# A change to a kernel

A Trainium2 kernel in raw Bass. Each change is traced through the code before it is run; then its result is given, and at the end why.

## The inputs

From the reference program:

~~~python
D_MODEL = 1024
BATCH = 1
SEQ = 1024
DEPTH = 1
DEC_BATCH = 8
DEC_SEQ = 1
PAST_LEN = 8192
PAGE_SIZE = 128
MIX_WIDTH = D_MODEL
SB_WIDTH = MIX_WIDTH // 2
SSM_WIDTH = MIX_WIDTH - SB_WIDTH
SB_HEAD_DIM = 64
SB_HEADS = SB_WIDTH // SB_HEAD_DIM
SB_BIAS_INIT = -8.0
SSM_GROUP = 16
SSM_GROUPS = SSM_WIDTH // SSM_GROUP
SSM_STATE = 64
D_FF = 2816
N_MEM = 256
X_HEADS = 4
X_HEAD_DIM = D_MODEL // X_HEADS
Q_BLOCK = 128
EPS = 1e-6
DT_MIN = 0.001
DT_MAX = 0.1
A_RE_CLIP = -1e-4
kernel_name = 'hymba_stickbreak_s5_macaron_step'
F32 = jnp.float32
~~~

The reference program's inputs, by name, type and shape:

~~~text
x_prompt: float32 [1, 1024, 1024]
x_sample: float32 [8, 1, 1024]
cache_k: float32 [1, 640, 128, 8, 64]
cache_v: float32 [1, 640, 128, 8, 64]
state_ssm_re: float32 [1, 8, 32, 64]
state_ssm_im: float32 [1, 8, 32, 64]
cache_mem_k: float32 [1, 8, 256, 4, 256]
cache_mem_v: float32 [1, 8, 256, 4, 256]
page_table: int32 [8, 64]
mem_prompt: float32 [1, 256, 1024]
g_ffn1: float32 [1, 1024]
w_ffn1_gate: float32 [1, 1024, 2816]
w_ffn1_up: float32 [1, 1024, 2816]
w_ffn1_down: float32 [1, 2816, 1024]
g_mix: float32 [1, 1024]
w_in: float32 [1, 1024, 2048]
sb_bias: float32 [1, 8]
ssm_a_re: float32 [1, 32, 64]
ssm_a_im: float32 [1, 32, 64]
ssm_log_dt: float32 [1, 32]
ssm_b_re: float32 [1, 32, 64, 16]
ssm_b_im: float32 [1, 32, 64, 16]
ssm_c_re: float32 [1, 32, 16, 64]
ssm_c_im: float32 [1, 32, 16, 64]
ssm_d: float32 [1, 512]
w_glu: float32 [1, 512, 512]
b_glu: float32 [1, 512]
g_sb_out: float32 [1, 512]
g_ssm_out: float32 [1, 512]
w_out: float32 [1, 1024, 1024]
g_xattn: float32 [1, 1024]
g_mem: float32 [1, 1024]
w_xq: float32 [1, 1024, 1024]
w_xk: float32 [1, 1024, 1024]
w_xv: float32 [1, 1024, 1024]
w_xo: float32 [1, 1024, 1024]
g_ffn2: float32 [1, 1024]
w_ffn2_gate: float32 [1, 1024, 2816]
w_ffn2_up: float32 [1, 1024, 2816]
w_ffn2_down: float32 [1, 2816, 1024]
g_final: float32 [1024]
~~~

## The kernel

This version passes the check below. Parts that the changes do not touch are left out, as marked.

~~~python
import math
from contextlib import ExitStack
import concourse.bass as bass
from concourse import mybir
from concourse.alu_op_type import AluOpType as ALU
F32 = mybir.dt.float32
F32R = mybir.dt.float32r
I32 = mybir.dt.int32
ACT = mybir.ActivationFunctionType
AX = mybir.AxisListType
ds = bass.ds
P = 128
EPS = 1e-6
KD = 8
NP = 1024
NS = 8
NT = NP + NS
D = 1024
# ... lines 19 to 34 left out
    def load(self, eng, n, c, src, shape=None):
# ... lines 36 to 40 left out
    def hi(self, act, n, c, turn, free=None, used=None):
# ... lines 42 to 66 left out
class Norm:
    def __init__(self, k, name, tiles, src, blocks, gain, hi, lo, square, tmp, root, aux, banks, first=None):
        self.first = first or (lambda t: 0)
        self.k, self.tiles, self.src, self.blocks, self.gain = k, tiles, src, blocks, gain
# ... lines 71 to 73 left out
    def act(self, act):
# ... lines 75 to 84 left out
        for t in range(len(self.tiles) + 1):
            if t < len(self.tiles):
# ... lines 87 to 94 left out
                act.activation(self.aux[:, 0, 0:n], self.k.ps[self.banks[t]][:, 0:n], ACT.Copy, scale=1.0 / (B * P),
                               bias=EPS).then_inc(self.rooted, 1)
# ... lines 97 to 143 left out
class Project:
    def __init__(self, k, name, count, src, hi, lo, tiles, banks, blocks=KD):
        self.k, self.count, self.src, self.hi_, self.lo_ = k, count, src, hi, lo
# ... lines 147 to 151 left out
    def bank(self, c, t):
# ... lines 153 to 159 left out
    def act(self, act, drain=None, ahead=True):
# ... lines 161 to 163 left out
        def step(n, c, turn):
            self.half = turn - 1
            if drain:
                for t, (t0, size) in enumerate(self.tiles):
                    act.wait_ge(self.summed, n * T + (t + 1 + W_RING * T))
                    drain(n, c, t, t0, size, self.bank(c, t))
            if not isinstance(n, int) or n + 3 < self.count:
                hi(n + 3, (c + 3) % 6, turn + ((c + 3) // 2 - c // 2))
# ... lines 172 to 180 left out
    def dve(self, v, drain=None, ahead=True):
        T = len(self.tiles)
        def step(n, c, turn):
            if drain:
                for t, (t0, size) in enumerate(self.tiles):
                    v.wait_ge(self.summed, n * T + (t + 1 + W_RING * T))
                    drain(n, c, t, t0, size, self.bank(c, t))
            if not isinstance(n, int) or n + 3 < self.count:
                self.w.lo(v, n + 3, (c + 3) % 6)
# ... lines 190 to 192 left out
    def pe(self, pe):
        T = len(self.tiles)
        pe.sem_inc(self.summed, W_RING * T)
        def step(n, c, turn):
            self.w.ready(pe, n)
            for t, (t0, size) in enumerate(self.tiles):
                pe.wait_ge(self.drained, n * T + (t + 1))
                for k in range(self.blocks):
                    i = three_passes(pe, self.k.ps[self.bank(c, t)][:, 0:size],
                                     self.k.whi[c % 3][:, k * P:(k + 1) * P], self.k.wlo[c % 3][:, k * P:(k + 1) * P],
                                     self.hi_[:, k, t0:t0 + size], self.lo_[:, k, t0:t0 + size], k == 0,
                                     k == self.blocks - 1)
                i.then_inc(self.summed, 1)
        each_unit(pe, self.count, step)
class Decode:
    PAGES = 64
    KC = 2
# ... lines 210 to 213 left out
        self.keys = a["cache_k"].rearrange("g p n -> p g n")
        self.values = a["cache_v"].rearrange("g p n -> p g n")
# ... lines 216 to 225 left out
        self.bias = k.at(f"{name}_bias", [P, NS])
        self.pages = k.at(f"{name}_pages", [1, NS * self.PAGES], I32)
        self.tables_in = k.sem(f"{name}_tables_in")
        self.consts = k.sem(f"{name}_consts")
# ... lines 230 to 235 left out
        self.kept = k.sem(f"{name}_kept")
        self.softplus_done = k.sem(f"{name}_softplus")
        self.sums = k.sem(f"{name}_sums")
        self.later = k.sem(f"{name}_later")
        self.logw = k.sem(f"{name}_logw")
        self.weighted = k.sem(f"{name}_w_done")
# ... lines 242 to 262 left out
        pool.affine_select(out=self.tri[:, :], in_=self.tri[:, :], compare_op=ALU.is_ge, fill=0.0, base=0,
                           pattern=[[-1, P]], channel_multiplier=1).then_inc(self.consts, 1)
        pool.affine_select(out=self.mask[:, :], in_=self.mask[:, :], compare_op=ALU.is_ge, fill=0.0, base=0,
                           pattern=[[1, 512]], channel_multiplier=-64).then_inc(self.consts, 1)
        pool.wait_ge(self.consts, 4)
        pool.affine_select(out=self.mask[:, :], in_=self.mask[:, :], compare_op=ALU.is_ge, fill=0.0, base=63,
                           pattern=[[-1, 512]], channel_multiplier=64).then_inc(self.consts, 1)
# ... lines 270 to 276 left out
    def score(self, v, b, c):
        r = c % self.KR
        keys = self.kt[:, r].rearrange("p (a n) -> p a n", a=self.KC)
# ... lines 280 to 298 left out
    def later_pages(self, v, b):
        v.wait_ge(self.sums, b * 2 + 2)
        last = 8 * (self.PAGES - 1)
# ... lines 302 to 332 left out
    def page_sums(self, pe, b):
# ... lines 334 to 336 left out
        pe.wait_ge(self.consts, 5)
        pe.matmul(self.k.ps[7][:, :], self.k.ones[:, :], self.e[:, :], start=True, stop=True).then_inc(self.sums, 1)
        pe.matmul(self.k.ps[6][:, :], self.tri[:, :], self.e[:, :], start=True, stop=True).then_inc(self.sums, 1)
    def weigh(self, pe, b, part):
        if part == 0:
            pe.wait_ge(self.weighted, b + 2)
        for j in range(8):
            g = part * 8 + j
            pe.wait_ge(self.v_in[j], b * 128 + (part + 1) * 16)
            pe.matmul(self.k.ps[6][0:NS, :], self.w[:, g * 8:(g + 1) * 8], self.vt[:, j], start=g == 0,
                      stop=g == self.PAGES - 1).then_inc(self.v_used, 1)
# ... lines 348 to 353 left out
class Kernel:
# ... lines 355 to 359 left out
    def sem(self, name):
        return self.nc.alloc_semaphore(name=name)
    def at(self, name, shape, dt=F32):
        size = 4
        for n in shape[1:]:
            size *= n
        t = self.nc.alloc_sbuf_tensor_at(name, shape, dt, offset=self.cursor)
        self.cursor += (size + 31) // 32 * 32
        return t
    def persistent(self):
# ... lines 370 to 376 left out
        self.ident = self.at("ident", [P, P])
# ... lines 378 to 381 left out
        self.psum = self.ctx.enter_context(nc.psum_tensor("banks", [P, 8 * 512], F32))
        self.ps = [self.psum[:, b * 512:(b + 1) * 512] for b in range(8)]
# ... lines 384 to 388 left out
    def samples_ahead(self):
        nc, a, o, ps = self.nc, self.a, self.o, self.ps
# ... lines 391 to 415 left out
        consts = self.sem("a_consts")
# ... lines 417 to 435 left out
        stores = self.sem("a_stores")
# ... lines 437 to 440 left out
        with nc.Block() as block:
            @block.sync
            def _(sp):
# ... lines 444 to 458 left out
                sp.dma_start(o["k_sample"], proj[:, 512:1024]).then_inc(stores, 16)
                sp.dma_start(o["v_sample"], proj[:, 1024:1536]).then_inc(stores, 16)
                sp.dma_start(self.qs_dram, proj[:, 0:512]).then_inc(stores, 16)
                sp.dma_start(self.us_dram, proj[:, 1536:2048]).then_inc(stores, 16)
                sp.wait_ge(stores, 64)
            @block.gpsimd
            def _(pool):
                pool.memset(self.ones[:, :], 1.0).then_inc(consts, 1)
                pool.memset(self.ident[:, :], 0.0).then_inc(consts, 1)
                pool.wait_ge(consts, 2)
                pool.affine_select(out=self.ident[:, :], in_=self.ident[:, :], compare_op=ALU.not_equal,
                                   fill=1.0, base=0, pattern=[[-1, P]], channel_multiplier=1).then_inc(consts, 1)
# ... lines 471 to 480 left out
            def _(act):
# ... lines 482 to 492 left out
                def turn_prompt(tb):
                    act.wait_ge(xt_ps, 2 * tb + 1)
                    act.activation(self.xT[:, 0:4, tb * P:(tb + 1) * P],
                                   ps[4][:, :].rearrange("p (k m) -> p k m", k=4), ACT.Copy).then_inc(xt_sb, 1)
# ... lines 497 to 505 left out
                for c in range(8):
                    act.wait_ge(used, IN0 + c + 1)
                    act.activation(proj[:, c * CH:(c + 1) * CH], ps[c % 4][0:NS, 0:CH], ACT.Copy).then_inc(in_sb, 1)
            @block.vector
            def _(dve_):
# ... lines 511 to 533 left out
                for half in range(2):
                    v.wait_ge(used, IN0)
                    v.scalar_tensor_tensor(out=x1[:, half * 512:(half + 1) * 512], in0=ps[4 + half][0:NS, :], scalar=0.5,
                                           in1=xs[:, half * 512:(half + 1) * 512], op0=ALU.mult,
                                           op1=ALU.add).then_inc(x1_done, 1)
                normalise(x1[:, :], 1, 6)
                v.wait_ge(xsT_ps, 1)
                v.tensor_copy(self.xT[:, :, NP:NT], ps[7][:, 0:KD * NS].rearrange("p (k m) -> p k m", k=KD)).then_inc(dve, 1)
            @block.tensor
            def _(pe):
                pe.wait_ge(consts, 3)
                def turn(src, bank, m, count):
                    for k in range(count):
                        i = pe.transpose(ps[bank][:, k * m:(k + 1) * m], src[:, k * P:(k + 1) * P], self.ident[0:m, 0:m])
                    return i
# ... lines 549 to 595 left out
    def ffn(self, name, tiles, gate, up, down, gain, decode=False):
        nc, a, ps = self.nc, self.a, self.ps
# ... lines 598 to 610 left out
        GATE = list(range(T))
        UP = list(range(T, 2 * T))
# ... lines 613 to 646 left out
        with nc.Block() as block:
            @block.sync
            def _(sp):
                def body(i, K, V, last):
# ... lines 651 to 661 left out
                    nxt = i + 1
# ... lines 663 to 680 left out
            def _(pool):
                pool.sem_inc(added, DR)
                def body(i, K, V, last):
# ... lines 684 to 688 left out
                    for m in range(TILES_DOWN):
# ... lines 690 to 695 left out
                        pool.tensor_tensor(x, x, dt_[:, m % DR, 0:n], ALU.add).then_inc(added, 1)
# ... lines 697 to 700 left out
            def _(act):
                act.sem_inc(silu, T)
                act.sem_inc(drained, 2)
                if decode:
                    act.sem_inc(d.weighted, 1)
# ... lines 706 to 714 left out
                def g_his(i, f):
                    for t, (t0, n) in enumerate(tiles):
                        act.wait_ge(g_done, i * (2 * T) + (f * T + t + 1 + T))
                        act.wait_ge(down_ps, i * TILES_DOWN + 1)
                        act.activation(ghi[:, f, t0:t0 + n], gt[:, t, 0:n], ACT.Copy).then_inc(g_hi, 1)
                def body(i, K, V, last):
# ... lines 721 to 734 left out
                    for m in range(TILES_DOWN):
# ... lines 736 to 738 left out
                        act.activation(dt_[:, m % DR, 0:n], ps[DOWN[m % 2]][:, 0:n], ACT.Copy,
                                       scale=0.5).then_inc(drained, 1)
# ... lines 741 to 746 left out
            def _(v):
# ... lines 748 to 757 left out
                def gs(i, f):
# ... lines 759 to 763 left out
                    for t, (t0, n) in enumerate(tiles):
                        v.wait_ge(g_hi, i * (2 * T) + (f * T + t + 1))
                        v.tensor_tensor(glo[:, f, t0:t0 + n], gt[:, t, 0:n], ghi[:, f, t0:t0 + n].bitcast(F32),
                                        ALU.subtract).then_inc(g_lo, 1)
                def body(i, K, V, last):
# ... lines 769 to 793 left out
                    if not last:
# ... lines 795 to 798 left out
                    if not last:
# ... lines 800 to 802 left out
            def _(pe):
# ... lines 804 to 808 left out
                def unit(i, c):
                    f, is_up = divmod(c, 2)
                    w.ready(pe, i * 6 + c)
                    for t, (t0, n) in enumerate(tiles):
                        pe.wait_ge(g_done if is_up else silu, i * (2 * T) + (f * T + t + 1))
                        bank = (UP if is_up else GATE)[t]
                        for k in range(KD):
                            last = three_passes(pe, ps[bank][:, 0:n], self.whi[c % 3][:, k * P:(k + 1) * P],
                                                self.wlo[c % 3][:, k * P:(k + 1) * P], hhi[:, k, t0:t0 + n],
                                                hlo[:, k, t0:t0 + n], k == 0, k == KD - 1)
                        last.then_inc(up_ps if is_up else gate_ps, 1)
                        yield
                def body(i, K, V, last):
                    parts = iter(range(8))
                    def cache_values():
                        if V:
                            d.weigh(pe, i - 1, next(parts))
# ... lines 826 to 836 left out
                    for m in range(TILES_DOWN):
                        t, k = divmod(m, KD)
# ... lines 839 to 852 left out
    def project_in(self):
        nc, a = self.nc, self.a
        self.cursor = self.arena
        self.qkvu = self.at("qkvu", [P, 16, NP])
        self.after_qkvu = self.cursor
        hhi = self.at("in_hhi", [P, KD, NP], F32R)
        hlo = self.at("in_hlo", [P, KD, NP], F32R)
# ... lines 860 to 864 left out
                       hhi, hlo, PROMPT_TILES, [0, 1, 2, 3])
        with nc.Block() as block:
            @block.sync
            def _(sp):
                proj.sp(sp)
            @block.scalar
            def _(act):
                proj.credits_drain(act)
                norm.act(act)
                def drain(n, c, t, t0, size, bank):
                    act.activation(self.qkvu[:, ds(n, 1), t0:t0 + size],
                                   self.ps[bank][:, 0:size].rearrange("p (a n) -> p a n", a=1), ACT.Copy).then_inc(proj.drained, 1)
                proj.act(act, drain)
            @block.vector
            def _(v):
                proj.credits_dve(v)
                norm.dve(v)
                proj.dve(v)
            @block.tensor
            def _(pe):
                norm.pe(pe)
                norm.ready(pe)
                proj.pe(pe)
    def attention(self):
# ... lines 889 to 1100 stand in the diff
        XW, SW = P + 40, P + 1
        place = self.place
        gt = [place(f"s_gt{i}", [P, T, L, C], 8 * i) for i in range(2)]
        tmp = [place(f"s_tmp{i}", [P, 2304], 16 + 9 * i) for i in range(2)]
        braw = [place(f"s_b{i}", [P, T, C], 34 + i) for i in range(2)]
        craw = [place(f"s_c{i}", [P, T, C], 36 + i) for i in range(2)]
        crow = [place(f"s_crow{i}", [P, 2, P], 38 + i) for i in range(2)]
        dbc = place("s_dbc", [C, G, C], 45)
        kg = place("s_kg", [C, G, P], 48)
        ck = [place(f"s_ck{i}", [P, T, L + 1, C], 81 + 9 * i) for i in range(2)]
        gm = [place(f"s_gm{i}", [P, T, P], 99 + 8 * i) for i in range(2)]
        toep = place("s_toep", [P, G, P], 115)
        bb = [place(f"s_bb{i}", [P, T, C], 131 + i) for i in range(2)]
        sm = place("s_small", [P, 26, T], 133)
        smi = place("s_small_int", [P, T], 134.7, I32)
        pw = place("s_pw", [P, 2, L + 1, T], 134.8)
        rows = place("s_rows", [P, 4, P], 136)
        s0 = place("s_s0", [P, 2, NS, T], 138)
        sn = place("s_sn", [P, 4, NS, T], 139)
        U = place("s_U", [P, G, L, C], 99)
        Us = place("s_Us", [40, G, L, C], 115)
        X = place("s_X", [P, G, XW], 0, ring=True)
        t = [place(f"s_t{i}", [P, T * P], 8 * i) for i in range(4)]
        rot = [place(f"s_rot{i}", [P, T, P], 48 + 8 * i) for i in range(2)]
        half = [place(f"s_half{i}", [P, T * P // 2], 16 + 4 * i) for i in range(2)]
        S = [place("s_S0", [P, T, SW], 32), place("s_S1", [P, T, SW], 22, ring=True)]
# ... lines 1127 to 1137 left out
        names = ("rows_in", "dt_in", "b_in", "c_in", "d_in", "u_in", "toep_in", "cleared", "quad", "taken", "v", "act",
                 "kg_added", "ystores", "split_hi", "split_lo", "gated")
        q = {n: self.sem(f"s_{n}") for n in names}
        groups_of = lambda i: slice(i // 2 * 8 + i % 2, i // 2 * 8 + 8, 2)
        quads, kinds = 0, {}
        for kind, n in (("rows", 1), ("U", 8), ("C", 1), ("X", 11), ("kernel", 8), ("G", 8), ("gsum", 16), ("final", 1), ("y", 8),
# ... lines 1144 to 1146 left out
        with nc.Block() as block:
            @block.sync
            def _(sp):
                for j, src in enumerate(("state_ssm_re", "state_ssm_im")):
                    sp.dma_start(rows[:, j], a[src].rearrange("b g p -> (b g p)").rearrange("(r x) -> r x", x=P)).then_inc(q["rows_in"], 16)
                for j, src in enumerate(("ssm_a_re", "ssm_a_im")):
                    sp.dma_start(rows[0:T, 2 + j], a[src].rearrange("g p -> (g p)").rearrange("(r x) -> r x", x=P)).then_inc(q["rows_in"], 16)
# ... lines 1154 to 1159 left out
                for j, src in enumerate(("ssm_b_re", "ssm_b_im")):
                    for e in range(2):
                        sp.dma_start(braw[j][e * 64:(e + 1) * 64], a[src].rearrange("(t e) p c -> e p t c", e=2)[e]).then_inc(q["b_in"], 16)
                for j, src in enumerate(("ssm_c_re", "ssm_c_im")):
                    for t_ in range(T):
                        sp.dma_start(crow[j][(t_ % 8) * C:(t_ % 8 + 1) * C, t_ // 8].rearrange("p (e x) -> p e x", e=2),
                                     a[src].rearrange("(t e) c p -> t c e p", e=2)[t_]).then_inc(q["c_in"], 16)
# ... lines 1167 to 1172 left out
                sp.wait_ge(q["taken"], kinds["final"] + 1)
                for j, dst in enumerate(("ssm_re_prompt", "ssm_im_prompt")):
                    sp.dma_start(o[dst].rearrange("g p -> (g p)").rearrange("(r x) -> r x", x=P), srows[0:T, j]).then_inc(q["ystores"], 16)
                for j, dst in enumerate(("ssm_re_sample", "ssm_im_sample")):
                    sp.dma_start(o[dst].rearrange("b (t x) -> (b t) x", x=P), srows[:, 2 + j]).then_inc(q["ystores"], 16)
                sp.wait_ge(q["taken"], kinds["turn"])
# ... lines 1179 to 1181 left out
            def _(pool):
                pool.memset(Us[:, :, :], 0.0).then_inc(q["cleared"], 1)
                pool.wait_ge(q["taken"], kinds["kernel"])
                pool.memset(toep[:, :, :], 0.0).then_inc(q["cleared"], 1)
            @block.scalar
            def _(act):
                glu.credits_drain(act)
                def take(kind, i, out, in_, func=ACT.Copy, last=True, **kw):
                    act.wait_ge(q["quad"], kinds[kind] + i + 1)
                    ins = act.activation(out, in_, func, **kw)
                    if last:
                        ins.then_inc(q["taken"], 1)
                def bank(kind, i):
                    return ps[(kinds[kind] + i) % 4]
                b0 = bank("rows", 0)
                take("rows", 0, s0[:, 0].rearrange("p b t -> p (b t)"), b0[:, 0:P], last=False)
                take("rows", 0, s0[:, 1].rearrange("p b t -> p (b t)"), b0[:, P:2 * P], last=False)
                take("rows", 0, sm[:, 1:3].rearrange("p i t -> p (i t)"), b0[:, 2 * P:2 * P + 2 * T])
                act.wait_ge(q["dt_in"], 32)
                act.activation(sm[:, 0], sm[:, 0], ACT.Exp).then_inc(q["act"], 1)
                act.wait_ge(q["v"], 2)
                act.activation(sm[:, 3], sm[:, 4], ACT.Exp).then_inc(q["act"], 1)
                act.wait_ge(q["v"], self.ssm_angle)
                act.activation(sm[:, 8:10], sm[:, 6:8], ACT.Sin).then_inc(q["act"], 1)
                for i in range(8):
                    take("U", i, U[:, :, i], bank("U", i).rearrange("p (g c) -> p g c", c=C))
                b1 = bank("C", 0)
                take("C", 0, craw[0][:, :, :].rearrange("p t c -> p (t c)"), b1[:, 0:256], last=False)
                take("C", 0, craw[1][:, :, :].rearrange("p t c -> p (t c)"), b1[:, 256:512])
                for i in range(11):
                    n = min(3, G - 3 * i)
                    take("X", i, X[:, 3 * i:3 * i + n].rearrange("p g n -> p (g n)"), bank("X", i)[:, 0:n * XW])
                for i in range(8):
                    take("kernel", i, kg[:, groups_of(i)], bank("kernel", i)[0:C, :].rearrange("p (g n) -> p g n", g=4))
                for i in range(8):
                    take("G", i, gm[i // 4][:, 4 * (i % 4):4 * (i % 4) + 4].rearrange("p t n -> p (t n)"), bank("G", i))
                for i in range(16):
                    b = bank("gsum", i)[:, 0:2 * XW].rearrange("p (i n) -> p i n", i=2)
                    for j in range(2):
                        take("gsum", i, S[j][:, i, 1:SW], b[:, j, 0:P], last=False)
                    take("gsum", i, gsm[:, :, i], b[:, :, XW - NS:XW])
                take("final", 0, srows[0:T, 0:2].rearrange("p i x -> p (i x)"), bank("final", 0)[0:T, 0:2 * P], last=False)
# ... lines 1224 to 1233 left out
                act.wait_ge(q["taken"], kinds["turn"] + 9)
                act.wait_ge(q["ystores"], 64)
                act.activation(ghi[:, :, :], gT[:, :, :], ACT.Copy).then_inc(q["split_hi"], 1)
                glu.act_ahead(act)
                def gate(n, c, tt, t0, size, bank_):
# ... lines 1239 to 1241 left out
                    act.activation(sig[:, m % 2, 0:size], ps[bank_][:, 0:size], ACT.Sigmoid,
                                   bias=self.b_glu[:, n:n + 1]).then_inc(glu.drained, 1)
                glu.act(act, gate, ahead=False)
            @block.vector
            def _(v):
                glu.credits_dve(v)
                n_v = [0]
                def step(ins):
                    n_v[0] += 1
                    ins.then_inc(q["v"], 1)
                    v.wait_ge(q["v"], n_v[0])
# ... lines 1253 to 1268 left out
                v.wait_ge(q["taken"], 1)
# ... lines 1270 to 1313 left out
                v.wait_ge(q["taken"], kinds["C"] + 1)
# ... lines 1315 to 1323 left out
                v.wait_ge(q["taken"], kinds["G"])
                v.tensor_tensor(kg[:, :, 0:C], kg[:, :, 0:C], dbc[:, :, :], ALU.add).then_inc(q["kg_added"], 2)
# ... lines 1326 to 1343 left out
                while n < P:
# ... lines 1345 to 1349 left out
                    if n < P:
                        nxt, spare = spare[0], spare[::-1]
# ... lines 1352 to 1357 left out
                v.wait_ge(q["taken"], kinds["gsum"] + 16)
# ... lines 1359 to 1384 left out
                v.tensor_tensor(glo[:, :, :], gT[:, :, :], ghi[:, :, :].bitcast(F32), ALU.subtract).then_inc(q["split_lo"], 1)
# ... lines 1386 to 1393 left out
            def _(pe):
                def quad(kind, i):
                    n = kinds[kind] + i
                    if n >= 4:
                        pe.wait_ge(q["taken"], n - 3)
                    return ps[n % 4]
                def done(ins):
# ... lines 1401 to 1418 left out
                pe.wait_ge(q["taken"], kinds["C"])
# ... lines 1420 to 1442 left out
                pe.wait_ge(q["taken"], kinds["gsum"])
# ... lines 1444 to 1475 left out
                pe.wait_ge(q["taken"], kinds["turn"])
# ... lines 1477 to 1485 left out
                pe.wait_ge(q["taken"], kinds["turn"] + 9)
                pe.wait_ge(q["split_lo"], 1)
                glu.pe(pe)
    def place(self, name, shape, kb, dt=F32, ring=False):
        off = (self.ring_start if ring else self.arena) + int(kb * 1024) // 32 * 32
        size = 4
        for n in shape[1:]:
            size *= n
        assert off + size <= (self.ring_end if ring else self.nc.sbuf_usable_end), name
        return self.nc.alloc_sbuf_tensor_at(name, shape, dt, offset=off)
    def memory(self):
        nc, a, o, ps = self.nc, self.a, self.o, self.ps
        NM = 256
        place = self.place
        rows = place("m_rows", [P, 2, D], 0)
# ... lines 1501 to 1514 left out
        rows_in, mT_ps, mT_sb, turned, out_sb, stores = (
            self.sem(f"m_{n}") for n in ("rows_in", "T_ps", "T_sb", "turned", "out_sb", "stores"))
        with nc.Block() as block:
            @block.sync
            def _(sp):
                sp.dma_start(rows[:, :, :], a["mem_prompt"].rearrange("(b p) n -> p b n", p=P)).then_inc(rows_in, 16)
                proj.sp(sp)
                for j, (name, src) in enumerate((("mem_k_prompt", mk), ("mem_v_prompt", self.mv))):
                    sp.wait_ge(out_sb, 4 * j + 4)
                    sp.dma_start(o[name].rearrange("(b p) n -> p b n", p=P), src[:, :, :]).then_inc(stores, 16)
                sp.wait_ge(stores, 32)
            @block.scalar
            def _(act):
                proj.credits_drain(act)
                proj.act_ahead(act)
                for i in range(4):
                    act.wait_ge(mT_ps, i + 1)
                    act.activation(mT[:, 2 * i:2 * i + 2].rearrange("p k n -> p (k n)"), ps[4 + i], ACT.Copy).then_inc(mT_sb, 1)
                act.wait_ge(mT_sb, 4)
                norm.act(act)
                def drain(n, c, t, t0, size, bank):
                    dst = (self.mkT, mvT)[c % 2]
                    act.activation(dst[:, ds(proj.half, 1), :], ps[bank][:, 0:size].rearrange("p (a n) -> p a n", a=1),
                                   ACT.Copy).then_inc(proj.drained, 1)
                proj.act(act, drain, ahead=False)
                for i in range(8):
                    act.wait_ge(turned, i + 1)
                    j, b, half = i // 4, i // 2 % 2, i % 2
                    act.activation((mk, self.mv)[j][:, b, half * 512:(half + 1) * 512], ps[4 + i % 4], ACT.Copy).then_inc(out_sb, 1)
# ... lines 1544 to 1550 left out
            def _(pe):
# ... lines 1552 to 1562 left out
                for i in range(8):
                    j, b, half = i // 4, i // 2 % 2, i % 2
                    if i >= 4:
                        pe.wait_ge(out_sb, i - 3)
# ... lines 1567 to 1569 left out
                    ins.then_inc(turned, 1)
    def add_product(self, name, weight, hi, lo, norm=None, before=None):
# ... lines 1572 to 1574 left out
        with nc.Block() as block:
# ... lines 1576 to 1587 left out
            def _(v):
# ... lines 1589 to 1593 left out
                def add(n, c, t, t0, size, bank):
                    x = self.xT[:, ds(n, 1), t0:t0 + size]
                    v.tensor_tensor(x, x, self.ps[bank][:, 0:size].rearrange("p (a n) -> p a n", a=1), ALU.add).then_inc(proj.drained, 1)
# ... lines 1597 to 1603 left out
    def mix(self):
        place = self.place
# ... lines 1606 to 1612 left out
        norm = Norm(self, "mix_n", ALL_TILES * 2, lambda k, t0, n: (self.oT, self.ossm)[k // 4][:, k % 4, t0:t0 + n], 4,
                    lambda k: self.gains[:, 6, k:k + 1], hi, lo, square, tmp, root, aux, [0, 1, 2, 3, 4, 5],
                    first=lambda t: 4 * (t // 3))
        def join(act):
            act.activation(self.oT[:, :, NP:NT], self.osT[:, :, :], ACT.Copy).then_inc(joined, 1)
            act.wait_ge(joined, 1)
        self.add_product("mix", "w_out", hi, lo, norm, join)
    def cross_queries(self):
        nc, a, place = self.nc, self.a, self.place
# ... lines 1622 to 1632 left out
        with nc.Block() as block:
# ... lines 1634 to 1637 left out
            def _(act):
# ... lines 1639 to 1641 left out
                def drain(n, c, t, t0, size, bank):
                    act.activation(self.qT[:, ds(n, 1), t0:t0 + size],
                                   self.ps[bank][:, 0:size].rearrange("p (a n) -> p a n", a=1), ACT.Copy).then_inc(proj.drained, 1)
# ... lines 1645 to 1656 left out
    def cross(self):
        nc, a, ps, place = self.nc, self.a, self.ps, self.place
# ... lines 1659 to 1670 left out
        qb = place("c_qb", [P, 2, D], 129.5)
# ... lines 1672 to 1679 left out
        with nc.Block() as block:
            @block.sync
            def _(sp):
                def load(n):
# ... lines 1684 to 1688 left out
                    src = a["cache_mem_k" if n < NS else "cache_mem_v"][n % NS].rearrange("(b p) n -> p b n", p=P)
# ... lines 1690 to 1751 left out
                v.tensor_reduce(sel[:, :], self.ident[0:32, 0:32].rearrange("p (h b) -> p b h", b=NS), AX.X, ALU.add).then_inc(q["kept"], 1)
# ... lines 1753 to 1787 left out
                v.tensor_tensor(masked[:, :], self.psum[0:32, 1024:2048], mask[:, :], ALU.mult).then_inc(q["kept"], 1)
# ... lines 1789 to 1846 left out
    def finish(self):
        nc, o, ps, place = self.nc, self.o, self.ps, self.place
# ... lines 1849 to 1853 left out
        rows = place("y_rows", [P, 4, D], 50)
        norm = Norm(self, "y_n", ALL_TILES, lambda k, t0, n: self.xT[:, k, t0:t0 + n], KD,
                    lambda k: self.gains[:, 5, k:k + 1], yT, None, square, tmp, root, aux, [0, 1, 2])
        turned, rows_sb = self.sem("y_turned"), self.sem("y_rows_sb")
# ... lines 1858 to 1934 left out
    for name, shape, _ in _OUTS:
# ... lines 1936 to 1939 left out
~~~

## The check

Each version is built for the chip and then run in the instruction-level simulator with its race detector on. The run must end, and the outputs must be finite and agree with the reference within bounds. A version can fail by a data race, a semaphore race, a deadlock, NaN or inf, wrong values, a read of memory that it has not written, or a refusal by the build. The simulator fills memory that was never written with NaN and refuses most reads of bytes that still belong to an earlier tile.

## Change 1, to the kernel above

~~~diff
--- before.py
+++ after.py
@@ -889,212 +889,191 @@
         nc, a, o, ps = self.nc, self.a, self.o, self.ps
         self.cursor = self.after_qkvu
         self.oT = self.at("oT", [P, 4, NT])
-        ktm, vtm = (self.at(f"at_{n}", [P, 8, P]) for n in ("k_rows", "v_rows"))
-        SLOTS = 4
-        z = self.at("at_z", [P, SLOTS, NP])
-        w = self.at("at_w", [P, SLOTS, NP])
-        e = self.place("at_e", [P, SLOTS, NP], 0, ring=True)
-        wT = self.at("at_wT", [P, 2, NP])
+        PAIRS, BLOCKS, HALF = 4, 8, 512
+        STEPS = PAIRS * BLOCKS
+        SLOTS = 3
+        EDGE = NP
+        keep = self.place("at_keep", [P, SLOTS, 2, NP + 4], 0, ring=True)
+        w = self.at("at_w", [P, SLOTS, 2, NP])
+        wT = self.at("at_wT", [P, 2, 2, NP])
+        ktm, vtm = (self.at(f"at_{n}", [P, 2, 8, P]) for n in ("k_rows", "v_rows"))
         bias = self.at("at_bias", [P, 8])
-        later = self.place("at_later", [P, P], 16, ring=True)
-        PAIRS = 4
-        UNITS = 16
-        BEHIND = 2
-        keys = lambda u: (u % 8 + 1) * P
+        minus = self.at("at_minus", [P, 8])
+        hide = self.place("at_hide", [P, P], 25, ring=True)
+        later = self.place("at_later", [P, P], 26, dt=F32R, ring=True)
+        one = self.place("at_one", [P, P], 27, dt=F32R, ring=True)
         MASKED = -1e30
-        LARGEST = 1e38
-        names = ("bias_in", "consts", "rows_ps", "k_rows", "v_rows", "stores", "z_ps", "z_sb", "exped",
-                 "cut", "logged", "soft", "scanned", "subtracted", "weighted", "turned", "wT", "pv", "out_sb")
+        names = ("bias_in", "signed", "consts", "edges", "z_ps", "kept", "chance", "scanned", "weighted", "turned", "taken",
+                 "k_rows", "v_rows", "stores", "pv", "out_sb")
         S = {n: self.sem(f"at_{n}") for n in names}
-        def behind(j, p):
-            if p >= BEHIND:
-                return j, 2 * (p - BEHIND)
-            return (j - 1, UNITS + 2 * (p - BEHIND)) if j else (None, None)
+        def chunks(s):
+            n = (s % BLOCKS + 1) * P
+            return [(n0, min(n, n0 + HALF)) for n0 in range(0, n, HALF)]
+        first_chunk = [0]
+        for s in range(STEPS):
+            first_chunk.append(first_chunk[-1] + len(chunks(s)))
+        items = []
+        for i in range(STEPS + 2):
+            if i < STEPS and i % BLOCKS == 0:
+                items += [("rows", i // BLOCKS, which, half) for which in range(2) for half in range(2)]
+            if 1 <= i <= STEPS:
+                items += [("turn", i - 1, h, c) for c in range(len(chunks(i - 1))) for h in range(2)]
+        number = {item: n for n, item in enumerate(items)}
+        of_rows = lambda j: [("rows", j, which, half) for which in range(2) for half in range(2)]
+        of_step = lambda s: [("turn", s, h, c) for c in range(len(chunks(s))) for h in range(2)]
         with nc.Block() as block:
             @block.sync
             def _(sp):
                 sp.dma_start(bias[:, :], a["sb_bias"].rearrange("(a n) -> a n", a=1).to_broadcast([P, 8])).then_inc(S["bias_in"], 16)
                 for j in range(PAIRS):
-                    for name, src, done in (("k_prompt", ktm, "k_rows"), ("v_prompt", vtm, "v_rows")):
+                    for name, rows, done in (("k_prompt", ktm, "k_rows"), ("v_prompt", vtm, "v_rows")):
                         sp.wait_ge(S[done], j * 2 + 2)
-                        sp.dma_start(o[name].rearrange("(b p) n -> p b n", p=P)[:, :, j * P:(j + 1) * P], src[:, :, :]).then_inc(S["stores"], 16)
+                        sp.dma_start(o[name].rearrange("(b p) n -> p b n", p=P)[:, :, j * P:(j + 1) * P], rows[:, j % 2]).then_inc(S["stores"], 16)
                 sp.wait_ge(S["stores"], PAIRS * 2 * 16)
             @block.gpsimd
             def _(pool):
-                pool.memset(later[:, :], 0.0).then_inc(S["consts"], 1)
+                pool.memset(hide[:, :], 0.0).then_inc(S["consts"], 1)
                 pool.wait_ge(S["consts"], 1)
-                pool.affine_select(out=later[:, :], in_=later[:, :], compare_op=ALU.is_gt, fill=MASKED, base=0,
+                pool.affine_select(out=hide[:, :], in_=hide[:, :], compare_op=ALU.is_gt, fill=MASKED, base=0,
                                    pattern=[[-1, P]], channel_multiplier=1).then_inc(S["consts"], 1)
+                pool.memset(keep[:, :, :, EDGE:EDGE + 4], 1.0).then_inc(S["edges"], 1)
             @block.scalar
             def _(act):
-                act.preload_act_table_set("natural_log_exp_and_others")
+                act.wait_ge(S["consts"], 2)
+                act.activation(later[:, :], hide[:, :], ACT.Copy).then_inc(S["consts"], 1)
+                act.activation(one[:, :], self.ident[:, :], ACT.Copy).then_inc(S["consts"], 1)
                 act.wait_ge(S["bias_in"], 16)
-                def exp(j, u):
-                    n, m = keys(u), j * UNITS + u
-                    b = 2 * j + u // 8
-                    act.wait_ge(S["z_ps"], m + 1)
-                    if m >= SLOTS:
-                        act.wait_ge(S["scanned"], m - SLOTS + 1)
-                        act.wait_ge(S["subtracted"], m - SLOTS + 1)
-                    scores = self.psum[:, (u % 2) * 1024:(u % 2) * 1024 + n]
-                    act.activation(e[:, u % SLOTS, 0:n], scores, ACT.Exp, bias=bias[:, b:b + 1], scale=0.125).then_inc(S["exped"], 1)
-                    act.activation(z[:, u % SLOTS, 0:n], scores, ACT.Identity, bias=bias[:, b:b + 1], scale=0.125).then_inc(S["z_sb"], 1)
-                def log(j, u):
-                    n, m = keys(u), j * UNITS + u
-                    act.wait_ge(S["cut"], m + 1)
-                    act.activation(e[:, u % SLOTS, 0:n], e[:, u % SLOTS, 0:n], ACT.Ln, bias=1.0).then_inc(S["logged"], 1)
-                def weigh(j, u):
-                    n, m = keys(u), j * UNITS + u
-                    act.wait_ge(S["subtracted"], m + 1)
-                    act.activation(w[:, u % SLOTS, 0:n], w[:, u % SLOTS, 0:n], ACT.Exp).then_inc(S["weighted"], 1)
-                def take(j, u):
-                    n, m = keys(u), j * UNITS + u
-                    act.wait_ge(S["turned"], m + 1)
-                    if m >= 2:
-                        act.wait_ge(S["pv"], m - 1)
-                    act.activation(wT[:, u % 2, 0:n], self.psum[:, 4 * 512:4 * 512 + n], ACT.Copy).then_inc(S["wT"], 1)
-                def out(j):
-                    act.wait_ge(S["pv"], j * UNITS + UNITS)
-                    act.activation(self.oT[:, j, 0:NP], self.psum[:, 6 * 512:8 * 512], ACT.Copy).then_inc(S["out_sb"], 1)
-                def rows(j):
-                    act.wait_ge(S["rows_ps"], j * 4 + 2)
-                    if j:
-                        act.wait_ge(S["stores"], j * 32)
-                    for half in range(2):
-                        act.activation(ktm[:, 4 * half:4 * half + 4], ps[4 + half].rearrange("p (b n) -> p b n", b=4),
-                                       ACT.Copy).then_inc(S["k_rows"], 1)
-                for j in range(PAIRS):
-                    for p in range(UNITS // 2):
-                        exp(j, 2 * p)
-                        exp(j, 2 * p + 1)
-                        if p == BEHIND:
-                            if j:
-                                out(j - 1)
-                            rows(j)
-                        of, first = behind(j, p)
-                        if of is not None:
-                            weigh(of, first)
-                            weigh(of, first + 1)
-                        log(j, 2 * p)
-                        log(j, 2 * p + 1)
-                        if of is not None:
-                            take(of, first)
-                            take(of, first + 1)
-                for p in range(BEHIND):
-                    first = UNITS + 2 * (p - BEHIND)
-                    weigh(PAIRS - 1, first)
-                    weigh(PAIRS - 1, first + 1)
-                    take(PAIRS - 1, first)
-                    take(PAIRS - 1, first + 1)
-                out(PAIRS - 1)
+                act.activation(minus[:, :], bias[:, :], ACT.Copy, scale=-1.0).then_inc(S["signed"], 1)
+                act.wait_ge(S["signed"], 1)
+                def odds(s):
+                    j, t, off = s // BLOCKS, s % SLOTS, NP - chunks(s)[-1][1]
+                    for c, (n0, n1) in enumerate(chunks(s)):
+                        m = first_chunk[s] + c
+                        act.wait_ge(S["z_ps"], m + 1)
+                        if s >= SLOTS:
+                            act.wait_ge(S["weighted"], 2 * (s - SLOTS) + 2)
+                        for h in range(2):
+                            act.activation(keep[:, t, h, off + n0:off + n1], ps[2 * (m % 2) + h][:, 0:n1 - n0], ACT.Sigmoid,
+                                           bias=minus[:, 2 * j + h:2 * j + h + 1], scale=-0.125).then_inc(S["kept"], 1)
+                        if s >= SLOTS:
+                            act.wait_ge(S["turned"], number[of_step(s - SLOTS)[-1]] + 1)
+                        for h in range(2):
+                            act.activation(w[:, t, h, n0:n1], ps[2 * (m % 2) + h][:, 0:n1 - n0], ACT.Sigmoid,
+                                           bias=bias[:, 2 * j + h:2 * j + h + 1], scale=0.125).then_inc(S["chance"], 1)
+                def take(item):
+                    n = number[item]
+                    act.wait_ge(S["turned"], n + 1)
+                    if item[0] == "rows":
+                        _, j, which, half = item
+                        if j >= 2:
+                            act.wait_ge(S["stores"], (j - 2) * 32 + 32)
+                            if which:
+                                act.wait_ge(S["pv"], (j - 1) * BLOCKS)
+                        rows = (ktm, vtm)[which]
+                        ins = act.activation(rows[:, j % 2, 4 * half:4 * half + 4],
+                                             ps[4 + n % 2].rearrange("p (b n) -> p b n", b=4), ACT.Copy)
+                        ins.then_inc(S["v_rows" if which else "k_rows"], 1)
+                    else:
+                        _, s, h, c = item
+                        n0, n1 = chunks(s)[c]
+                        if s >= 2:
+                            act.wait_ge(S["pv"], s - 1)
+                        act.activation(wT[:, s % 2, h, n0:n1], ps[4 + n % 2][:, 0:n1 - n0], ACT.Copy).then_inc(S["taken"], 1)
+                def out(s):
+                    j, half = s // BLOCKS, s % BLOCKS // 4
+                    act.wait_ge(S["pv"], s + 1)
+                    act.activation(self.oT[:, j, half * HALF:(half + 1) * HALF], ps[6 + half], ACT.Copy).then_inc(S["out_sb"], 1)
+                for i in range(STEPS + 3):
+                    if i < STEPS:
+                        if i % BLOCKS == 0:
+                            for item in of_rows(i // BLOCKS):
+                                take(item)
+                        odds(i)
+                    if 1 <= i <= STEPS:
+                        for item in of_step(i - 1):
+                            take(item)
+                    if i >= 3 and (i - 3) % 4 == 3:
+                        out(i - 3)
             @block.vector
             def _(v):
-                def cut(j, u):
-                    n, m = keys(u), j * UNITS + u
-                    v.wait_ge(S["exped"], m + 1)
-                    v.tensor_scalar(e[:, u % SLOTS, 0:n], e[:, u % SLOTS, 0:n], LARGEST, None, ALU.min).then_inc(S["cut"], 1)
-                def scan(j, u):
-                    n, t, m = keys(u), u % SLOTS, j * UNITS + u
-                    v.wait_ge(S["logged"], m + 1)
-                    v.wait_ge(S["z_sb"], m + 1)
-                    v.tensor_tensor(e[:, t, 0:n], e[:, t, 0:n], z[:, t, 0:n], ALU.max).then_inc(S["soft"], 1)
-                    v.wait_ge(S["soft"], m + 1)
-                    if m >= SLOTS:
-                        v.wait_ge(S["turned"], m - SLOTS + 1)
-                    back = e[:, t, n - 1::-1]
-                    v.tensor_tensor_scan(w[:, t, n - 1::-1], back, back, 0.0, ALU.add, ALU.max).then_inc(S["scanned"], 1)
-                    v.wait_ge(S["scanned"], m + 1)
-                    v.tensor_tensor(w[:, t, 0:n], z[:, t, 0:n], w[:, t, 0:n], ALU.subtract).then_inc(S["subtracted"], 1)
-                def rows(j):
-                    v.wait_ge(S["rows_ps"], j * 4 + 4)
-                    if j:
-                        v.wait_ge(S["stores"], j * 32)
-                        v.wait_ge(S["pv"], j * UNITS)
-                    for half in range(2):
-                        v.tensor_copy(vtm[:, 4 * half:4 * half + 4], ps[6 + half].rearrange("p (b n) -> p b n", b=4)).then_inc(S["v_rows"], 1)
-                def step(j, p):
-                    if p < UNITS // 2 and j < PAIRS:
-                        cut(j, 2 * p)
-                        cut(j, 2 * p + 1)
-                        if p == BEHIND:
-                            rows(j)
-                    of, first = (j, 2 * (p - 1)) if p else (j - 1, UNITS - 2)
-                    if of >= 0:
-                        scan(of, first)
-                        scan(of, first + 1)
-                for j in range(PAIRS):
-                    for p in range(UNITS // 2):
-                        step(j, p)
-                step(PAIRS, 0)
+                v.wait_ge(S["edges"], 1)
+                for s in range(STEPS):
+                    t, n = s % SLOTS, chunks(s)[-1][1]
+                    m = first_chunk[s + 1]
+                    for h in range(2):
+                        v.wait_ge(S["kept"], 2 * m - 1 + h)
+                        back = keep[:, t, h, NP - 1:(NP - n - 1 if n < NP else None):-1]
+                        v.tensor_tensor_scan(back, back, back, 1.0, ALU.mult, ALU.min).then_inc(S["scanned"], 1)
+                    for h in range(2):
+                        v.wait_ge(S["chance"], 2 * m - 1 + h)
+                        v.wait_ge(S["scanned"], 2 * s + h + 1)
+                        v.tensor_tensor(w[:, t, h, 0:n], w[:, t, h, 0:n], keep[:, t, h, NP - n + 1:NP + 1],
+                                        ALU.mult).then_inc(S["weighted"], 1)
             @block.tensor
             def _(pe):
-                def scores(j, u):
-                    h, qb, m = u // 8, u % 8, j * UNITS + u
-                    n = keys(u)
-                    rows = slice(h * 64, h * 64 + 64)
-                    if m >= 2:
-                        pe.wait_ge(S["z_sb"], m - 1)
-                    base = (u % 2) * 1024
-                    for n0 in range(0, n, 512):
-                        n1 = min(n, n0 + 512)
-                        pe.matmul(self.psum[:, base + n0:base + n1], self.qkvu[rows, j, qb * P:(qb + 1) * P],
-                                  self.qkvu[rows, 4 + j, n0:n1], start=True, stop=n1 < n)
-                    i = pe.matmul(self.psum[:, base + n - P:base + n], self.ident[:, :], later[:, :], start=False, stop=True)
-                    i.then_inc(S["z_ps"], 1)
-                def turn(j, u):
-                    m = j * UNITS + u
-                    pe.wait_ge(S["weighted"], m + 1)
-                    if m:
-                        pe.wait_ge(S["wT"], m)
-                    for kb in range(u % 8 + 1):
-                        i = pe.transpose(self.psum[:, 2048 + kb * P:2048 + (kb + 1) * P], w[:, u % SLOTS, kb * P:(kb + 1) * P],
-                                         self.ident[:, :])
+                def scores(s):
+                    j, qb = s // BLOCKS, s % BLOCKS
+                    for c, (n0, n1) in enumerate(chunks(s)):
+                        m = first_chunk[s] + c
+                        last = n1 == (qb + 1) * P
+                        if m >= 2:
+                            pe.wait_ge(S["chance"], 2 * (m - 1))
+                        for h in range(2):
+                            rows = slice(h * 64, h * 64 + 64)
+                            i = pe.matmul(ps[2 * (m % 2) + h][:, 0:n1 - n0], self.qkvu[rows, j, qb * P:(qb + 1) * P],
+                                          self.qkvu[rows, 4 + j, n0:n1], start=True, stop=not last)
+                        if last:
+                            for h in range(2):
+                                i = pe.matmul(ps[2 * (m % 2) + h][:, n1 - n0 - P:n1 - n0], one[:, :], later[:, :],
+                                              start=False, stop=True)
+                        i.then_inc(S["z_ps"], 1)
+                def turn(item):
+                    n = number[item]
+                    if n >= 2:
+                        before = items[n - 2]
+                        if before[0] == "rows":
+                            pe.wait_ge(S["v_rows" if before[2] else "k_rows"], before[1] * 2 + before[3] + 1)
+                        else:
+                            pe.wait_ge(S["taken"], sum(x[0] == "turn" for x in items[:n - 1]))
+                    if item[0] == "rows":
+                        _, j, which, half = item
+                        for b in range(4):
+                            i = pe.transpose(ps[4 + n % 2][:, b * P:(b + 1) * P],
+                                             self.qkvu[:, (4, 8)[which] + j, (half * 4 + b) * P:(half * 4 + b + 1) * P], self.ident[:, :])
+                    else:
+                        _, s, h, c = item
+                        n0, n1 = chunks(s)[c]
+                        pe.wait_ge(S["weighted"], 2 * s + h + 1)
+                        for b in range((n1 - n0) // P):
+                            i = pe.transpose(ps[4 + n % 2][:, b * P:(b + 1) * P], w[:, s % SLOTS, h, n0 + b * P:n0 + (b + 1) * P],
+                                             self.ident[:, :])
                     i.then_inc(S["turned"], 1)
-                def values(j, u):
-                    h, qb, m = u // 8, u % 8, j * UNITS + u
-                    pe.wait_ge(S["wT"], m + 1)
+                def values(s):
+                    j, qb = s // BLOCKS, s % BLOCKS
+                    if qb == 0:
+                        pe.wait_ge(S["v_rows"], 2 * j + 2)
+                    if j and qb % 4 == 0:
+                        pe.wait_ge(S["out_sb"], 2 * (j - 1) + qb // 4 + 1)
+                    pe.wait_ge(S["taken"], sum(x[0] == "turn" for x in items[:number[of_step(s)[-1]] + 1]))
                     for kb in range(qb + 1):
-                        i = pe.matmul(self.psum[h * 64:h * 64 + 64, 3072 + qb * P:3072 + (qb + 1) * P],
-                                      vtm[:, kb, h * 64:h * 64 + 64], wT[:, u % 2, kb * P:(kb + 1) * P],
-                                      start=kb == 0, stop=kb == qb)
+                        for h in range(2):
+                            i = pe.matmul(ps[6 + qb // 4][h * 64:h * 64 + 64, qb % 4 * P:(qb % 4 + 1) * P],
+                                          vtm[:, j % 2, kb, h * 64:h * 64 + 64], wT[:, s % 2, h, kb * P:(kb + 1) * P],
+                                          start=kb == 0, stop=kb == qb)
                     i.then_inc(S["pv"], 1)
-                pe.wait_ge(S["consts"], 2)
-                def rows(j):
-                    if j:
-                        pe.wait_ge(S["wT"], j * UNITS)
-                        pe.wait_ge(S["out_sb"], j)
-                    for src, bank in ((4 + j, 4), (8 + j, 6)):
-                        for b in range(8):
-                            i = pe.transpose(self.psum[:, bank * 512 + b * P:bank * 512 + (b + 1) * P],
-                                             self.qkvu[:, src, b * P:(b + 1) * P], self.ident[:, :])
-                            if b % 4 == 3:
-                                i.then_inc(S["rows_ps"], 1)
-                    pe.wait_ge(S["k_rows"], j * 2 + 2)
-                    pe.wait_ge(S["v_rows"], j * 2 + 2)
-                def back(j, u, between=None):
-                    turn(j, u)
-                    if between:
-                        scores(*between)
-                    turn(j, u + 1)
-                    values(j, u)
-                    values(j, u + 1)
-                scores(0, 0)
-                scores(0, 1)
-                for j in range(PAIRS):
-                    for p in range(UNITS // 2):
-                        nxt = j * UNITS + 2 * p + 2
-                        first, second = ((divmod(nxt, UNITS), divmod(nxt + 1, UNITS)) if nxt < PAIRS * UNITS else (None, None))
-                        if first:
-                            scores(*first)
-                        if p == BEHIND:
-                            rows(j)
-                        of, u = behind(j, p)
-                        if of is not None:
-                            back(of, u, second)
-                        elif second:
-                            scores(*second)
-                for p in range(BEHIND):
-                    back(PAIRS - 1, UNITS + 2 * (p - BEHIND))
+                pe.wait_ge(S["consts"], 4)
+                scores(0)
+                for i in range(STEPS + 2):
+                    if i < STEPS and i % BLOCKS == 0:
+                        for item in of_rows(i // BLOCKS):
+                            turn(item)
+                    if i + 1 < STEPS:
+                        scores(i + 1)
+                    if i >= 2:
+                        values(i - 2)
+                    if 1 <= i <= STEPS:
+                        for item in of_step(i - 1):
+                            turn(item)
     def ssm(self):
         nc, a, o, ps = self.nc, self.a, self.o, self.ps
         T, L, C, G = 16, 8, 16, 32
~~~

### Trace

1. Hunk by hunk, all in `attention`.
- Buffers: `z` and `e` go. `keep` [P,3,2,1028], `hide`, `later` and `one` sit in the ring; `w`, `wT`, `ktm`, `vtm` become larger; `minus` is new.
- Bookkeeping: `chunks`, `first_chunk`, `items` and `number` are built in Python.
- SP: stores read `rows[:, j % 2]`, with the same semaphore `stores`.
- Pool: builds `hide`, sets the edge of `keep` to 1.0, increments `edges`.
- ACT: `odds` (two sigmoids, banks 0-3), `take` (banks 4, 5), `out` (banks 6, 7).
- DVE: product scan and one multiply per head.
- PE: `scores`, `turn`, `values`, with waits on `chance`, `taken`, `out_sb`.

2. Does the memory fit? `keep` takes 3·2·1028·4 = 24672 bytes, below 25 KiB; `one` ends at 27.5 KiB. In `ssm`, `s_S1` at ring 22 takes 16·129·4 = 8256 bytes, ending above 30 KiB, so the ring is long enough. The arena side is 64 KiB of `qkvu`, 16.1 of `oT`, 24 of `w`, 16 of `wT`, 16 of rows, about 136.2 KiB. `s_sn` at 139 plus 2 KiB already fits there.

3. Are the scan indices right? Key k of a step with n keys is written at `off + n0`, off = 1024 - n. For n = 128, keys occupy 896..1023; `back` runs 1023 down to stop 895, exclusive. For n = 1024 the stop is None. After it, position off+k holds the product over k' ≥ k. The multiply reads `NP - n + 1:NP + 1`, so key k gets the product over k' > k, and the last key reads element 1024. That element is written by `pool.memset(keep[:, :, :, EDGE:EDGE + 4], 1.0)`, and the vector engine begins with `v.wait_ge(S["edges"], 1)`. The `min` with the same operand changes nothing, since the state never exceeds 1.

4. Does the mask give finite numbers? `hide` keeps zero where row > column, else -1e30. `one` times `later` adds it to the diagonal block. The sigmoids then give 1 for `keep` and 0 for `w`. Both F32R operands are written as F32R by ACT, and PE waits for `consts` 4. The Trainium skill does not say anything against an fp32 start followed by an F32R accumulation in one group; the flags, `stop=not last` then `start=False, stop=True`, are consistent.

5. Score banks. Step 0: one chunk, m = 0, banks 0 and 1. Step 4 has n = 640, chunks m = 4 and 5, banks 0-1 and 2-3. PE waits `chance` ≥ 2(m-1), which is both heads of chunk m-2; `kept` reads precede them on ACT, a strict FIFO. DVE waits `kept` 2m-1+h with m = `first_chunk[s + 1]`: for s = 4 that is 11 and 12, the two increments of chunk 5. `chance` counts alike. Closed.

6. Reuse of `keep` and `w` slots, s = 3: `weighted` ≥ 2 covers both heads of step 0; the write to `w` also waits for `turned` past the last item of step 0. PE issues turns in the order of `items`: rows of i, then step i-1. The numbers agree.

7. Banks 4 and 5. Item n waits until item n-2 is taken: rows through `before[1] * 2 + before[3] + 1`, turns through a count of `items[:n - 1]`. ACT takes in the same order. `wT` slot s%2 waits `pv` ≥ s-1, which is `values(s - 2)`. Closed.

8. Output banks. `out(3)` reads bank 6 at i = 6 after `pv` 4; `values(8)` waits `out_sb` ≥ 1 and `values(12)` waits 2. The heads write partitions 0-63 and 64-127, so the zero regions differ by quadrant.

9. Can the engines wait in a circle? PE at trip i needs `chance` from `odds(i)`, which needs `scores(i)` issued in trip i-1 and step i-3 turned in trip i-2. `values(i-2)` needs takes that ACT makes in its trip i-1. At i = 16 the rows of pair 2 need `pv` 8, given by PE trip 9. The last trips, `values(31)` at i = 33 and `out(31)` at i = 34, are inside both loops. No cycle.

10. Reuse of the row buffers. `ktm` and `vtm` have two slots, `j % 2`. ACT rewrites slot 0 for pair 2 after `act.wait_ge(S["stores"], (j - 2) * 32 + 32)`, that is `stores` ≥ 32. Which increments can reach 32? SP issues k of pair 0, v of pair 0, k of pair 1, v of pair 1, each +16 on the single semaphore `stores`. Its only waits between them are on `k_rows` and `v_rows`.

11. Is pair 1 held until pair 0 has landed? In `take` the store wait stands under `if j >= 2:`, so pair 1's rows are copied at i = 8 with no wait on `stores`, and SP then sends both of pair 1's stores. In the removed code `if j: act.wait_ge(S["stores"], j * 32)` kept pair 1's rows, and therefore its stores, behind the full completion of pair 0's. That gate is gone.

12. So when ACT waits for 32, up to four DMAs may be outstanding. The Trainium skill's page on DMA says that completion is not FIFO per issuing engine, and that two DMAs in flight sharing one semaphore let a wait pass on the later one's early engine completions. Here pair 0's k plus pair 1's k already makes 32 while pair 0's v store may still be reading `vtm[:, 0]`.

13. Does anything else order pair 0's stores before that wait? `pv` ≥ 8 covers PE reads of `vtm`, not the DMA's. SP itself waits on `stores` only at the end, for 128. At j = 3 the wait for 64 is open in the same way to pair 2's increments. The value 32 does not identify the completions it needs, and the overwrite of slot 0 is left unordered with the store's read. In ordinary timing pair 0's stores finish long before, so values would come out right; the hazard is one of ordering.

14. Other places. `minus` is written before `signed` is waited on. `consts` reaches 4 through Pool's two increments, then ACT's two after its wait for 2. SP's `k_rows` counts come from ACT alone. All close.

15. Weighing: arithmetic, space, banks and progress hold up. What stands open is `stores`, whose intermediate thresholds 32 and 64 can be met by different DMAs now that the rows are double-buffered. It exists on every schedule as a missing order, and the semaphore check should meet it at ACT's wait for pair 2, before any wrong value. The forecast is a semaphore race; a pass remains possible only if same-queue stores are counted as ordered.

Verdict before the run: it fails with a semaphore race (chance of passing: 17 in 100).

### Result

The version failed with a semaphore race.

~~~text
SemaphoreRace: Activation (I-10734) waits for semaphore $113 at_stores >= 32, which can be met by SP (I-10388) (incremented it to 16), SP (I-10390) (incremented it to 32) and also by SP (I-10392) (incremented it to 48), SP (I-10394) (incremented it to 64): on hardware the wait may pass after either.
~~~

## Trying a fix

Steps 10 to 13 found it: I-10734 is ACT's wait for 32 before pair 2; I-10388 and I-10390 are pair 0's stores, I-10392 and I-10394 pair 1's. Gating each pair's stores on SP orders them while keeping ACT's copies double-buffered; it covers the wait for 64 too.

~~~diff
--- before.py
+++ after.py
@@ -927,4 +927,6 @@
                 sp.dma_start(bias[:, :], a["sb_bias"].rearrange("(a n) -> a n", a=1).to_broadcast([P, 8])).then_inc(S["bias_in"], 16)
                 for j in range(PAIRS):
+                    if j:
+                        sp.wait_ge(S["stores"], j * 32)
                     for name, rows, done in (("k_prompt", ktm, "k_rows"), ("v_prompt", vtm, "v_rows")):
                         sp.wait_ge(S[done], j * 2 + 2)
~~~

SP now issues pair j only after all j * 32 earlier increments, so every increment beyond 32 or 64 is ordered after those that ACT counts. The final wait for 128 is unchanged. SP waits only on its own issued DMAs, so no circle forms. The remaining risk is a second fault hidden by the early stop, in the F32R mask accumulation, the scan or the numerical bounds; the counts checked from the code speak for a pass. Chance of passing: 85 in 100.

The patched version passed the check.

The run confirms that ordering SP's stores removes the race; the patched version was not run on a chip. It cures the fault with more order than needed: the wait for 96 at j = 3 guards no later partial wait. Overlap of consecutive pairs' stores is given up. "each pair's" is too wide: `if j:` exempts pair 0. SP waits not only on its own DMAs: `sp.wait_ge(S[done], j * 2 + 2)` waits on ACT.

## Why change 1 failed

An increment that a wait does not count, and that could help to meet it in place of one it counts, is safe only if ordered after the wait or after the increments it counted. The DMA page of the Trainium skill gives the ground: completions are not FIFO per issuing engine. Before the change, ACT's gate held the k rows, and its vector twin the v rows, until earlier stores landed; step 11 quotes only the first. A chip could overwrite `vtm` under its store and spoil `v_prompt` (not run).

The trace in hindsight. The forecast before the first run was right, and by the reported cause. Steps 10 to 12 decided it. The sum of two whole k stores in step 12 is too simple: where the stores use the same rings, a later write in a ring follows an earlier read, so there the count passes early only through engines that run ahead, as the sentence before it says. Recounted: 24672 bytes for `keep`, about 136.2 KiB on the arena side, 11 and 12 for `kept` at step 4, and 32, 64 and 128 for `stores`. The remark in step 13 that pair 0's stores "finish long before" is a guess at timing. Its wait of 64 at j = 3 is the same fault by the code, and SP's new wait at j = 2 closes it. The patched version leaves space, scan, mask, banks and turns untouched, so those closures stand under the check.

To carry over. When a buffer written out by DMA gets more slots, recheck each intermediate wait on the shared store semaphore: if the next slot's stores can be in flight before that wait and are not ordered after the completions it counts, the count no longer says which store landed.
